# A change to a kernel

A Trainium2 kernel in raw Bass. Each change is traced through the code before it is run; then its result is given, and at the end why.

## The inputs

From the reference program:

~~~python
D_MODEL = 2048
BATCH = 1
SEQ = 256
DEPTH = 1
D_RNN = 2048
N_RNN_BLOCKS = 8
RNN_BLOCK = D_RNN // N_RNN_BLOCKS
CONV_WIDTH = 4
LRU_C = 8.0
N_Q_HEADS = 32
N_KV_HEADS = 4
HEAD_DIM = 64
Q_GROUP = N_Q_HEADS // N_KV_HEADS
WINDOW = 128
ATTN_BLOCK = 128
ROPE_THETA = 10000.0
D_FF = 4 * D_MODEL
RMS_EPS = 1e-6
NEG_INF = -1e30
IN_SPLITS = (D_RNN, D_RNN, N_Q_HEADS * HEAD_DIM, N_KV_HEADS * HEAD_DIM, N_KV_HEADS * HEAD_DIM, D_MODEL, D_MODEL)
IN_OFFSETS = tuple(int(o) for o in np.cumsum(IN_SPLITS)[:-1])
D_IN = int(sum(IN_SPLITS))
ATT_HEADS = 8
ATT_QK_DIM = 64
ATT_V_DIM = 2 * ATT_QK_DIM
D_ATT = ATT_HEADS * ATT_V_DIM
D_ATT_QK = ATT_HEADS * 2 * ATT_QK_DIM
Q_BLOCK = 128
D_SSM = D_MODEL // 2
SSM_GROUP = 16
SSM_GROUPS = D_SSM // SSM_GROUP
SSM_STATE = 64
DT_MIN = 1e-3
DT_MAX = 1e-1
IN_SIZES = (D_ATT_QK, D_ATT_QK, D_ATT, D_ATT, D_SSM, D_SSM, D_MODEL, D_MODEL)
N_IN = sum(IN_SIZES)
_drawn_inputs = setup_inputs
def setup_inputs(seed=0):
    out = dict(first_inputs(seed))
    for name, value in second_inputs(seed + 1).items():
        if name != "x":
            out[name + "_2"] = value
    return out
def setup_inputs(seed=0):
    import zlib
    import numpy as np
    out = dict(_drawn_inputs(seed))
    spreads = {}
    factors = {'b_rg_a': 8.0,
     'b_rg_x': 8.0,
     'attn_sinks': 3.726,
     'ln_gain_2': 8.0,
     'q_norm_gain_2': 8.0,
     'k_norm_gain_2': 8.0,
     'lambda_q1_2': 8.0,
     'lambda_k1_2': 8.0,
     'lambda_q2_2': 64.0,
     'lambda_k2_2': 64.0,
     'subln_gain_2': 64.0,
     'ssm_lambda_re_2': 64.0,
     'ssm_lambda_im_2': 64.0,
     'ssm_log_dt_2': 64.0,
     'ssm_b_re_2': 64.0,
     'ssm_b_im_2': 64.0,
     'ssm_c_re_2': 64.0,
     'ssm_c_im_2': 64.0,
     'ssm_d_2': 7.525,
     'w_glu_2': 3.001,
     'b_glu_2': 64.0}
    for name, (base, spread) in spreads.items():
        noise = np.random.default_rng([zlib.crc32(name.encode()), seed]).standard_normal(out[name].shape)
        drawn = base * np.exp(spread * noise) if base else spread * noise
        out[name] = __import__('jax').numpy.asarray(drawn.astype(out[name].dtype))
    for name, factor in factors.items():
        out[name] = (out[name] * factor).astype(out[name].dtype)
    return out
~~~

## The kernel

This version passes the check below. Parts that the changes do not touch are left out, as marked.

~~~python
from contextlib import ExitStack, contextmanager
import numpy as np
import concourse.bass as bass
from concourse import mybir
P = 128
F32 = mybir.dt.float32
F32R = mybir.dt.float32r
I32 = mybir.dt.int32
ALU = mybir.AluOpType
ACT = mybir.ActivationFunctionType
AX = mybir.AxisListType
ds = bass.ds
SEQ, D, DFF = 256, 2048, 8192
TT = SEQ // P
KT = D // P
NC = 512
QPC = NC // P
RING = 4
LEAD = RING - 1
NH = D // NC
EPS = 1e-6
# ... lines 22 to 30 left out
class Chain:
    def __init__(self, eng, sem):
        self.eng, self.sem, self.base, self.n, self.at, self.per = eng, sem, 0, 0, None, 0
    def mark(self, ins):
        ins.then_inc(self.sem, 1)
        self.n += 1
        return ins
    def wait(self):
        value = self.base + self.n
        self.eng.wait_ge(self.sem, value if self.at is None else self.at * self.per + value)
# ... lines 41 to 47 left out
        self.at, self.per, self.n = i, per, 0
# ... lines 49 to 51 left out
        self.at, self.n = None, 0
# ... lines 53 to 56 left out
    at, out = 0, {}
# ... lines 58 to 64 left out
def griffin_block_then_ssm_block(nc, a, inv_freq, out):
    with ExitStack() as ctx:
# ... lines 67 to 74 left out
        def sem(name):
            return ctx.enter_context(nc.semaphore(name))
        raw = sb("raw", [P, RING, 2, NC])
        w_hi = sb("w_hi", [P, RING, 2, NC], F32R)
        w_lo = sb("w_lo", [P, RING, 2, NC], F32R)
        h_hi = sb("h_hi", [P, KT, SEQ], F32R)
        h_lo = sb("h_lo", [P, KT, SEQ], F32R)
# ... lines 82 to 96 left out
        small = sb("small", [P, 64])
# ... lines 98 to 103 left out
        ssq = sb("ssq", [P, TT, NH])
# ... lines 105 to 122 left out
        acc = [ps(f"acc{n}", [P, 2 * NC]) for n in range(2)]
        tps = ps("tps", [P, 2 * NC])
# ... lines 125 to 128 left out
        hi_ready, lo_ready, pe_used = sem("hi_ready"), sem("lo_ready"), sem("pe_used")
        stg_ready, tps_ready, tps_hi = sem("stg_ready"), sem("tps_ready"), sem("tps_hi")
        tps_free = sem("tps_free")
        side_landed = sem("side_landed")
        mix_post_landed = sem("mix_post_landed")
        post_landed, lam_landed, b_landed = sem("post_landed"), sem("lam_landed"), sem("b_landed")
# ... lines 135 to 143 left out
        sq_ready, ms_ready, rstd_ready = sem("sq_ready"), sem("ms_ready"), sem("rstd_ready")
# ... lines 145 to 172 left out
        z2_ready, gated = sem("z2_ready"), sem("gated")
        y2_turned, y2_hi, y2_out = sem("y2_turned"), sem("y2_hi"), sem("y2_out")
        x_final = sem("x_final")
# ... lines 176 to 181 stand in the diff
        o_xr, o_yr, o_q = 0, D, 2 * D
        o_k = 3 * D
        o_gr = o_k + NC
        o_ga = o_gr + D
# ... lines 186 to 188 left out
        S = KT // 2
        K8 = 8
        PAIR = S + K8 // 2
        U_KV, U_QX = 0, 1
# ... lines 193 to 196 left out
        U_END = U_MLP + 8 * NH
        U_U = U_END
        U_ZS = U_U + 2
        U_Q = U_ZS + 2
        U_GLU = U_Q + 8
# ... lines 202 to 204 left out
        G_U, G_ZS, G_Q, G_GLU = U_U * S, U_ZS * S, U_Q * S, U_GLU * S
# ... lines 206 to 209 left out
        T_MIX = T_QX + NH
        T_MLP_IN = T_MIX + NH
        T_MLP = T_MLP_IN + NH
        T_N2 = T_MLP + 4 * NH
        T_A = T_N2 + NH
        T_B = T_A
        H_X, H_MIX, H_MLP_IN, H_MLP = 0, NH, 2 * NH, 3 * NH
        H_N2 = H_MLP + 4 * NH
# ... lines 218 to 274 left out
        rstd, half_rstd = small[:, 6:8], small[:, 10:12]
# ... lines 276 to 290 left out
        def _(sp):
            x_in = a["x"][0].rearrange("(t p) d -> p t d", p=P)
            x_view = slab_i[:, :, :].rearrange("p (t k) c -> p t (k c)", t=TT)
            def load(weights, col, k0, g, s):
                if not isinstance(g, int) or g >= RING:
                    sp.wait_ge(lo_ready, g - LEAD)
                src = weights[k0 * P:(k0 + 2) * P, col]
                sp.dma_start(raw[:, s % RING, :, :], src.rearrange("(t p) n -> p t n", p=P)).then_inc(raw_landed[s % RING], 16)
            def unit(weights, col, g0, k_tiles=KT, k0=0):
                for s in range(k_tiles // 2):
# ... lines 301 to 314 stand in the diff
                unit(w_in, ds(past(i, NC, o_xr), NC), past(i, 2 * S, (U_QX + 1) * S))
            with sp.Fori(1, 3) as i:
                for j in range(2):
                    unit(w_in, ds(past(i, 2 * NC, o_yr + j * NC), NC), past(i, 2 * S, (U_YR + j) * S))
            with sp.Fori(1, NH + 1) as i:
                for j, (w, o) in enumerate(((w_in, o_gr), (a["w_rnn_proj"][0], 0), (w_in, o_ga), (a["w_attn_proj"][0], 0))):
# ... lines 321 to 324 left out
            with sp.Fori(1, NH + 1) as f:
                for j in range(4):
                    unit(w_up, ds(past(f, D, j * NC), NC), past(f, 8 * S, (U_MLP + j) * S))
                for j in range(4):
                    for s in range(S):
                        sp.wait_ge(lo_ready, past(f, 8 * S, (U_MLP + 4 + j) * S + s - LEAD))
                        sp.dma_start(raw[:, s % RING, :, :],
                                     w_down[ds(past(f, D, 2 * s * P), 2 * P), j * NC:(j + 1) * NC]
                                     .rearrange("(t p) n -> p t n", p=P)).then_inc(raw_landed[s % RING], 16)
# ... lines 334 to 358 left out
        def _(pool):
# ... lines 360 to 388 left out
            def phase(f, j):
# ... lines 390 to 395 left out
                pool.wait_ge(ident_ready, 1)
                pool.dma_start(trig_dram[span(f, 8, j)].rearrange("o p c -> p (o c)"), table.rearrange("p n c -> p (n c)"))\
# ... lines 398 to 405 stand in the diff
                        for g, name in enumerate(("w_rg_a", "w_rg_x")):
                            for b in range(2):
# ... lines 408 to 441 left out
                    pool.wait_ge(pe_used, U_OUT * S)
                    pool.dma_start(slab_f[:, 0:8, :].rearrange("p k c -> p (k c)"),
                                   a["norm_mix_post"].broadcast_to([P, D])).then_inc(mix_post_landed, 16)
                    pool.wait_ge(pe_used, U_OUT * S + 4)
# ... lines 446 to 523 left out
        def _(act):
# ... lines 525 to 527 left out
            def split_hi(i, stride, const, j):
                act.wait_ge(raw_landed[j % RING], lin(i, stride // RING * 16, 16 * ((const + j) // RING + 1)))
                if i is not None or const + j >= RING:
                    act.wait_ge(pe_used, lin(i, stride, const + j - LEAD))
                nc.scalar.activation(w_hi[:, j % RING], raw[:, j % RING], ACT.Copy).then_inc(hi_ready, 1)
            def steps(i, stride, const, hooks=None, subgroups=S, start=0):
                for j in range(start, subgroups):
                    split_hi(i, stride, const, j + LEAD)
                    for f in (hooks or {}).get(j, []):
                        f()
            def unit_over(i, stride, const):
                act.wait_ge(pe_used, lin(i, stride, const + S))
            def evac_hi(dest, t_index, scale=1.0):
                act.wait_ge(tps_ready, t_index)
                settle()
                if isinstance(scale, float):
                    nc.scalar.activation(dest, feat(tps), ACT.Copy, scale=scale).then_inc(tps_hi, 1)
                    return
                for b in range(QPC):
                    ins = nc.scalar.activation(dest[:, b, :], tps[:, b * SEQ:(b + 1) * SEQ], ACT.Copy,
                                               scale=scale[:, b:b + 1])
                ins.then_inc(tps_hi, 1)
# ... lines 550 to 556 left out
            def x_high(c, t0, col, halves=(0, 1)):
                for half in halves:
                    if half:
                        act.wait_ge(tps_ready, t0 + c + 1)
                    else:
                        act.wait_ge(x_half, {0: 0, T_MLP_IN: NH, T_N2: 2 * NH}[t0] + c + 1)
# ... lines 563 to 569 stand in the diff
                else:
                    act.wait_ge(x_new, first_x + c + 1)
                for t in range(TT):
                    ins = nc.scalar.activation(e_tok[:, t, c * NC:(c + 1) * NC], x_tok[:, t, c * NC:(c + 1) * NC],
# ... lines 574 to 579 stand in the diff
                nc.scalar.activation(pi2[:, 1, :], pi2[:, 0, :], ACT.Sin, scale=0.5).then_inc(sin_ready, 1)
            def exponentials():
                act.wait_ge(lam_exp, 1)
                nc.scalar.activation(lam4[:, 2:4], lam4[:, 0:2], ACT.Exp)
                nc.scalar.activation(s5p[:, 2, :], s5p[:, 9, :], ACT.Exp).then_inc(lam_exp, 1)
                nc.scalar.activation(lru[:, 1, :], lru[:, 0, :], ACT.Exp, scale=-1.0).then_inc(e_lam_ready, 1)
            def row_copy(index):
                act.wait_ge(row_ready, index)
                nc.scalar.activation(row[:, :], side[0][:, 0:SEQ], ACT.Copy).then_inc(row_copied, 1)
            mix_gain = pt1[:, COL1["norm_mix_pre"]:COL1["norm_mix_pre"] + KT]
# ... lines 590 to 608 stand in the diff
                ins = nc.scalar.activation(v_tok[:, t, :], tok(acc[0])[:, t, SEQ:2 * SEQ], ACT.Copy, scale=rstd[:, t:t + 1])
            ins.then_inc(v_ready, 1)
            def attention(i, c):
                def q_copy():
# ... lines 613 to 616 left out
                    nc.scalar.activation(q_c, feat(tps), ACT.Copy).then_inc(tps_free, 1)
# ... lines 618 to 668 left out
            def gates(c):
# ... lines 670 to 674 left out
                for m in range(QPC):
                    nc.scalar.activation(r4[:, m, :], tps[:, m * SEQ:(m + 1) * SEQ], ACT.Tanh, scale=0.5,
                                         bias=half_b[:, c * QPC + m:c * QPC + m + 1])
                for m in range(QPC):
                    ins = nc.scalar.activation(i4[:, m, :], side[m // 2][:, m % 2 * SEQ:(m % 2 + 1) * SEQ], ACT.Tanh,
                                               scale=0.5, bias=half_b[:, KT + c * QPC + m:KT + c * QPC + m + 1])
# ... lines 681 to 692 left out
            def root(c):
                act.wait_ge(d_ready, c + 1)
                nc.scalar.activation(r4, r4, ACT.Sqrt).then_inc(root_ready, 1)
# ... lines 696 to 724 left out
            def mix_high(i, c):
                evac_hi(slab_dr[:, span(i, QPC, QPC * c, QPC), :], lin(i, 1, T_MIX + c + 1), 0.5)
# ... lines 727 to 735 left out
            def s5_trig_():
                act.wait_ge(s5_ang, 1)
                nc.scalar.activation(s5p[:, 3, :], s5p[:, 3, :], ACT.Exp)
                nc.scalar.activation(s5p[:, 5, :], s5p[:, 4, :], ACT.Sin, scale=0.5)
# ... lines 740 to 746 stand in the diff
                    if c == NH - 1 and t == 0:
                        act.wait_ge(acc_half, 1)
                    elif c == NH - 1:
                        unit_over(None, 0, u * S)
# ... lines 751 to 756 stand in the diff
                x_squares(0, first_x)
                x_high(1, t0, col)
                steps(None, 0, g0, None, 2, start=1)
                x_squares(1, first_x)
                steps(None, 0, g0, None, 3, start=2)
                x_high(2, t0, col)
# ... lines 763 to 770 left out
            def mlp_units(f, b):
                def whole_turns(j):
# ... lines 773 to 777 left out
                    nc.scalar.activation(k_round, k_round, ACT.Copy, bias=-ROUND).then_inc(k_ready, 1)
                def halves(j):
# ... lines 780 to 784 left out
                    nc.scalar.activation(table[:, 0, :], sq5, ACT.Copy, scale=-2.0, bias=1.0).then_inc(half_ready, 1)
# ... lines 786 to 793 left out
                for n in range(8):
# ... lines 795 to 807 left out
                    if n < 4:
                        unit_over(f, 8 * S, u * S)
                        act.wait_ge(stg_ready, lin(f, 4, T_MLP + 4 * b + n))
                        if n == 0 and f is None:
                            act.wait_ge(rstd_ready, 3)
                        for t in range(TT):
                            ins = nc.scalar.activation(tmp[:, t, :], tok(acc[u % 2])[:, t, :], ACT.Relu, scale=rstd[:, t:t + 1])
                        ins.then_inc(acc_free[u % 2], 1)
            mlp_units(None, 0)
# ... lines 817 to 826 stand in the diff
            def b_blocks(c):
                if c == 0:
                    act.wait_ge(b_bar_ready, 1)
                for n in range(2):
                    for g in range(2):
                        at = slice(64 * g, 64 * g + 64)
# ... lines 833 to 842 left out
            def c_copy(c):
                act.wait_ge(c_turned, c + 1)
                nc.scalar.activation(c_t[:, 0, :], tps[:, 2 * P:3 * P], ACT.Copy)
                nc.scalar.activation(c_t[:, 1:3, :], tps[:, 2 * P:4 * P].rearrange("p (n c) -> p n c", n=2), ACT.Copy,
                                     scale=-1.0).then_inc(c_copied, 1)
# ... lines 848 to 851 left out
            def z_tanh_(c):
                act.wait_ge(acc_free[(U_ZS + c) % 2], (U_ZS + c) // 2 + 1)
                nc.scalar.activation(z_th, z_lin, ACT.Tanh, scale=0.5).then_inc(tanh_ready, 1)
# ... lines 855 to 863 left out
            for c in range(8):
# ... lines 865 to 871 left out
                for t in range(TT):
                    ins = nc.scalar.activation(dg_tok[:, t, c * NC:(c + 1) * NC], tok(acc[u % 2])[:, t, :], ACT.Copy,
                                               scale=rstd[:, t:t + 1])
# ... lines 875 to 880 left out
            for c in range(2):
# ... lines 882 to 885 left out
                for m in range(QPC):
                    ins = nc.scalar.activation(rec4[:, m, :], acc[(U_GLU + c) % 2][:, m * SEQ:(m + 1) * SEQ], ACT.Tanh,
                                               scale=0.5, bias=half_glu[:, c * QPC + m:c * QPC + m + 1])
# ... lines 889 to 891 left out
            def qk_copy(i):
                act.wait_ge(qk_turned, i + 1)
                for n in range(2):
                    ins = nc.scalar.activation(qk_c[:, 2 * n:2 * n + 2, :], feat(tps)[:, 2 * n:2 * n + 2, :], ACT.Copy,
                                               scale=gains2[:, n:n + 1])
# ... lines 897 to 961 left out
        def _(dve):
            chain = Chain(dve, v_chain)
            V = nc.vector
            def split_lo(i, stride, const, j):
                dve.wait_ge(hi_ready, lin(i, stride, const + j + 1))
                V.tensor_tensor(w_lo[:, j % RING], raw[:, j % RING], w_hi[:, j % RING].bitcast(F32), ALU.subtract)\
                    .then_inc(lo_ready, 1)
            def steps(i, stride, const, hooks=None, subgroups=S, start=0, ahead=None):
                for j in range(start, subgroups):
                    for f in (ahead or {}).get(j, []):
                        f()
                    split_lo(i, stride, const, j + LEAD)
                    for f in (hooks or {}).get(j, []):
                        f()
            def unit_over(i, stride, const):
                dve.wait_ge(pe_used, lin(i, stride, const + S))
            def evac_lo(hi, lo, hi_index, scale=1.0):
                dve.wait_ge(tps_hi, hi_index)
                if isinstance(scale, float):
                    V.scalar_tensor_tensor(lo, feat(tps), scale, hi.bitcast(F32), ALU.mult, ALU.subtract)\
                        .then_inc(tps_free, 1)
# ... lines 983 to 986 left out
                ins.then_inc(tps_free, 1)
            def mean_square(columns, sq_index):
                dve.wait_ge(sq_ready, sq_index)
                if columns > 1:
                    chain.link(V.tensor_reduce(small[:, 8:10], ssq[:, :, 0:columns], AX.X, ALU.add))
                    src = small[:, 8:10]
                else:
                    src = ssq[:, :, 0]
# ... lines 995 to 1005 stand in the diff
                chain.link(V.scalar_tensor_tensor(r, k, -PI_A, x, ALU.mult, ALU.add))
                chain.link(V.scalar_tensor_tensor(r, k, -PI_B, r, ALU.mult, ALU.add))
                chain.link(V.scalar_tensor_tensor(r, k, -PI_C, r, ALU.mult, ALU.add))
                return V.tensor_scalar(r, r, SAFE_PI, -SAFE_PI, ALU.min, ALU.max)
            def x_low(c, hi_index, col, halves=(0, 1)):
# ... lines 1011 to 1020 stand in the diff
                            ins.then_inc(x_half_lo, 1)
                        elif b == 3:
                            ins.then_inc(tps_free, 1)
            def rotary_angles():
# ... lines 1025 to 1034 left out
                chain.wait()
# ... lines 1036 to 1038 left out
            def cosines():
# ... lines 1040 to 1044 left out
                dve.wait_ge(rstd_ready, 1)
# ... lines 1046 to 1049 left out
            def lambdas():
# ... lines 1051 to 1061 left out
                chain.wait()
# ... lines 1063 to 1084 left out
            def rotate(bank, heads, t, dest, twice):
# ... lines 1086 to 1092 left out
                for d in dest:
                    chain.mark(V.tensor_tensor(d[:, :, 0, :], xc[:, :, 0, :], xs[:, :, 1, :], ALU.subtract))
                    ins = V.tensor_tensor(d[:, :, 1, :], xc[:, :, 1, :], xs[:, :, 0, :], ALU.add)
                    if d is not dest[-1] or not twice:
                        chain.mark(ins)
# ... lines 1098 to 1113 stand in the diff
            for t in range(TT):
                both = stg[:, t, :].rearrange("p (h e u f) -> p h e u f", e=2, u=2, f=32)
                ins = rotate(tok(acc[0]), 4, t, [both[:, :, e] for e in range(2)], t == TT - 1)
# ... lines 1117 to 1129 left out
            def attention(i, c):
# ... lines 1131 to 1140 left out
                def totals(p):
# ... lines 1142 to 1144 left out
                    V.reciprocal(of[:, :, 10:12], of[:, :, 8:10]).then_inc(total_ready, 1)
                def y_lo(p):
                    at = span(i, QPC, QPC * c + p)
                    hi, lo = (s[:, at, :].rearrange("p o (t c) -> p (o t) c", t=TT) for s in (slab_fr, slab_hr))
                    dve.wait_ge(att_hi, lin(i, 4, 4 * c + p + 1))
                    V.tensor_tensor(lo, y_banks, hi.bitcast(F32), ALU.subtract).then_inc(att_out, 1)
# ... lines 1151 to 1270 left out
            def b_bar():
                dve.wait_ge(b_landed, 64)
                dve.wait_ge(pe_used, U_OUT * S)
# ... lines 1274 to 1283 left out
                chain.wait()
                V.memset(v_tok[:, 0, :], 0.0).then_inc(b_bar_ready, 1)
            def out_gained(c, tiles=slice(0, TT)):
                u = U_OUT + c
                at = slice(c * NC, (c + 1) * NC)
                ins = V.tensor_tensor(e_tok[:, tiles, at], tok(acc[u % 2])[:, tiles, :],
                                      post[:, 0:1, at].broadcast_to([P, tiles.stop - tiles.start, NC]), ALU.mult)
                if tiles.stop == TT:
                    ins.then_inc(acc_free[u % 2], 1)
                else:
                    chain.mark(ins)
# ... lines 1295 to 1306 stand in the diff
            def residual(c, scaled):
                at = slice(c * NC, (c + 1) * NC)
                for t in range(TT):
                    ins = V.scalar_tensor_tensor(x_tok[:, t, at], scaled[:, t, at], rstd[:, t:t + 1], x_tok[:, t, at],
                                                 ALU.mult, ALU.add)
                ins.then_inc(x_new, 1)
            def first_residual(scaled):
                for at, done in ((slice(0, SEQ), x_first), (slice(SEQ, NC), x_new)):
                    for t in range(TT):
                        ins = V.scalar_tensor_tensor(x_tok[:, t, at], scaled[:, t, at], rstd[:, t:t + 1], x_tok[:, t, at],
                                                     ALU.mult, ALU.add)
# ... lines 1318 to 1325 stand in the diff
                steps(None, 0, g0, None, 1)
                if scaled is e_tok:
                    dve.wait_ge(acc_free[(U_OUT + NH - 1) % 2], (U_OUT + NH - 1) // 2 + 1)
                    chain.wait()
                residual(3, scaled)
                steps(None, 0, g0, None, 2, start=1)
                x_low(2, hi_index, col)
                steps(None, 0, g0, None, 4, start=2)
                x_low(3, hi_index, col)
# ... lines 1335 to 1342 stand in the diff
            dve.sem_inc(stg_ready, NH)
            def gained(c):
                u = U_END - 4 + c
                at = slice(c * NC, (c + 1) * NC)
# ... lines 1347 to 1357 left out
            def mlp_units(f, b):
                for n in range(8):
# ... lines 1360 to 1373 left out
                    if n == 7 and b == NH - 1:
# ... lines 1375 to 1377 left out
                        for t, pe_over in enumerate((lambda: dve.wait_ge(acc_half, 2), lambda: unit_over(f, 8 * S, (U_END - 1) * S))):
# ... lines 1379 to 1391 left out
                    elif b == 0:
                        unit_over(f, 8 * S, u * S)
                        V.tensor_copy(e_tok[:, :, at], tok(acc[u % 2])).then_inc(acc_free[u % 2], 1)
                    else:
                        unit_over(f, 8 * S, u * S)
                        dve.wait_ge(acc_free[u % 2], lin(f, 4, u // 2 - 3))
                        V.tensor_tensor(e_tok[:, :, at], e_tok[:, :, at], tok(acc[u % 2]), ALU.add).then_inc(acc_free[u % 2], 1)
            mlp_units(None, 0)
# ... lines 1400 to 1407 stand in the diff
            steps(None, 0, G_U, start=5)
            dve.wait_ge(rstd_ready, 5)
            V.tensor_scalar(half_rstd, rstd, 0.5, None, ALU.mult)
# ... lines 1411 to 1413 left out
            def u_out(c):
                unit_over(None, 0, G_U + c * S)
                V.tensor_tensor(u_feat[:, c * QPC:(c + 1) * QPC, :], feat(acc[(U_U + c) % 2]), rows, ALU.mult)\
                    .then_inc(acc_free[(U_U + c) % 2], 1)
            def z_out(c):
# ... lines 1419 to 1421 left out
                V.tensor_tensor(z_lin, feat(acc[(U_ZS + c) % 2]), rows, ALU.mult).then_inc(acc_free[(U_ZS + c) % 2], 1)
# ... lines 1423 to 1566 left out
            for i in range(NH):
                steps(None, 0, G_A + PAIR * i, beside[2 * i])
                steps(None, 0, G_A + PAIR * i + S, beside[2 * i + 1], 4)
                dve.wait_ge(pe_used, G_A + PAIR * (i + 1))
# ... lines 1571 to 1573 left out
            def merge(i, c):
                steps(i, PAIR, G_B + PAIR * c + S, None, 4)
                dve.wait_ge(pe_used, lin(i, PAIR, G_B + PAIR * c + PAIR))
# ... lines 1577 to 1581 left out
            def merged_low(i, c):
                at = span(i, QPC, QPC * c, QPC)
                dve.wait_ge(tps_hi, lin(i, 1, H_B + c + 1))
                V.scalar_tensor_tensor(slab_gr[:, at, :], feat(tps), 0.5, slab_dr[:, at, :].bitcast(F32),
                                       ALU.mult, ALU.subtract).then_inc(tps_free, 1)
# ... lines 1587 to 1592 left out
            for c in range(NH):
# ... lines 1594 to 1596 left out
                if c == NH - 1:
                    dve.wait_ge(acc_half, 3)
                    V.tensor_tensor(x_tok[:, 0, at], x_tok[:, 0, at], tok(acc[(U_O + c) % 2])[:, 0, :], ALU.add).then_inc(x_final, 1)
                    unit_over(None, 0, G_O + c * S)
                    V.tensor_tensor(x_tok[:, 1, at], x_tok[:, 1, at], tok(acc[(U_O + c) % 2])[:, 1, :], ALU.add).then_inc(x_final, 1)
                    break
                unit_over(None, 0, G_O + c * S)
                V.tensor_tensor(x_tok[:, :, at], x_tok[:, :, at], tok(acc[(U_O + c) % 2]), ALU.add).then_inc(x_final, 1)
                if c < NH - 2:
                    dve.wait_ge(x_final, c + 1)
                    dve.sem_inc(acc_free[(U_O + c) % 2], 1)
# ... lines 1608 to 1615 stand in the diff
                    pe.wait_ge(acc_free[par], lin(i, u_stride // 2, u // 2))
# ... lines 1617 to 1622 stand in the diff
                            o = acc[par][:, t * NC:(t + 1) * NC]
                            c = slice(t * P, (t + 1) * P)
                            for e in range(2):
                                wh, wl = w_hi[:, s % RING, e, :], w_lo[:, s % RING, e, :]
                                T.matmul(o, hi[:, 2 * s + e, c], wh, start=False, stop=False)
                                T.matmul(o, hi[:, 2 * s + e, c], wl, start=False, stop=False)
                                ins = T.matmul(o, lo[:, 2 * s + e, c], wh, start=False, stop=e == 1)
                            ins.then_inc((acc_half, pe_used)[t], 1)
                        break
                    for e in range(2):
                        k = 2 * s + e
                        first, last = k == 0, k == k_tiles - 1
                        wh, wl = w_hi[:, s % RING, e, :], w_lo[:, s % RING, e, :]
                        if by_feature:
                            for m in range(QPC):
                                o = acc[par][:, m * SEQ:(m + 1) * SEQ]
                                c = slice(m * P, (m + 1) * P)
                                T.matmul(o, wh[:, c], hi[:, k, :], start=first and m % 2 == 0, stop=False,
                                         skip_group_check=True)
                                T.matmul(o, wh[:, c], lo[:, k, :], start=False, stop=False, skip_group_check=True)
                                ins = T.matmul(o, wl[:, c], hi[:, k, :], start=False, stop=last, skip_group_check=True)
                        else:
                            for t in range(TT):
                                o = acc[par][:, t * NC:(t + 1) * NC]
                                c = slice(t * P, (t + 1) * P)
                                T.matmul(o, hi[:, k, c], wh, start=first, stop=False)
                                T.matmul(o, hi[:, k, c], wl, start=False, stop=False)
                                ins = T.matmul(o, lo[:, k, c], wh, start=False, stop=last)
                        if e == 1:
                            ins.then_inc(pe_used, 1)
                        for f in hooks.get(k, []):
                            f()
            def turn(i, stride, t_index, blocks=QPC):
                pe.wait_ge(stg_ready, lin(i, stride, t_index + 1))
                if i is not None or t_index:
                    pe.wait_ge(tps_free, lin(i, stride, t_index))
# ... lines 1659 to 1663 left out
            def keep_turning(times):
                for n in range(times):
                    T.transpose(side[1][:, n % 4 * P:(n % 4 + 1) * P], ident[:, :], ident[:, :])
            def turn_x(c, t0, first_x):
                if first_x is None:
                    pe.wait_ge(x_landed[c], 16)
                elif c:
                    pe.wait_ge(x_new, first_x + c + 1)
                if t0 or c >= 2:
                    pe.wait_ge(tps_free, t0 + max(c - 1, 0))
                for half, done in enumerate((x_half, tps_ready)):
                    if c == 0 and first_x is not None:
                        pe.wait_ge(x_new if half else x_first, first_x + 1 if half else first_x // NH + 1)
                    for t in range(TT):
                        for b in (2 * half, 2 * half + 1):
                            ins = T.transpose(x_bank(c, b)[:, t * P:(t + 1) * P],
                                              x_tok[:, t, c * NC + b * P:c * NC + (b + 1) * P], ident[:, :])
                    ins.then_inc(done, 1)
            pe.wait_ge(ident_ready, 1)
            def turn_rows(n):
                pe.wait_ge(rows_landed[n], 16 * len((OTHER_ROWS, SECOND_ROWS)[n]))
# ... lines 1685 to 1698 stand in the diff
                    ins = T.matmul(side[0][:, t * P:(t + 1) * P], rstd[:, t:t + 1].broadcast_to([P, P]), ident[:, :],
                                   start=True, stop=True)
                ins.then_inc(row_ready, 1)
            def turn_gain():
                pe.wait_ge(gain_landed, 16)
                T.transpose(acc[1][:, 0:KT], stg[0:KT, 0, 0:P], ident[0:KT, 0:KT]).then_inc(pt_ready, 1)
            keep_turning(10)
# ... lines 1706 to 1716 stand in the diff
                    if p == 0:
                        pe.wait_ge(tps_free, lin(i, 1, c + T_QX + 1))
                    else:
# ... lines 1720 to 1748 left out
            pe.wait_ge(tps_free, T_K + 1)
# ... lines 1750 to 1776 left out
            def mix_unit(i, c, n, hooks=None):
                hi, lo = ((h_hi, h_lo), (slab_er, slab_ir), (h_hi, h_lo), (slab_fr, slab_hr))[n]
# ... lines 1779 to 1787 left out
            for c in range(NH):
                unit(None, 0, (U_OUT + c) * S, 0, U_OUT + c, slab_dr, slab_gr,
                     hooks={5: [lambda: turn(None, 0, T_MIX + NH - 1)]} if c == 0 else None,
                     before={6: [lambda: pe.wait_ge(tps_free, T_MIX + NH)]} if c == 0 else None, halves=c == NH - 1)
            keep_turning(WARM[0])
            turn_x(0, T_MLP_IN, 0)
            def mlp_units(f, b):
# ... lines 1795 to 1812 stand in the diff
                    ins = T.transpose(tps[:, n * P:(n + 1) * P], v_tok[:, 0, n * P:(n + 1) * P], ident[:, :])
                ins.then_inc(b_turned, 1)
            def turn_c(c):
# ... lines 1816 to 1819 left out
            def bu_pair(n):
                if n == 0:
                    pe.wait_ge(row_copied, 2)
                    pe.wait_ge(acc_free[U_U % 2], U_U // 2 + 1)
# ... lines 1824 to 1927 left out
            for c in range(NH):
                unit(None, 0, G_O + c * S, 0, U_O + c, slab_dr, slab_gr,
                     hooks={5: [lambda: turn(None, 0, T_B + NH - 1)]} if c == 0 else None,
                     before={6: [lambda: pe.wait_ge(tps_free, T_B + NH)]} if c == 0 else None, halves=c == NH - 1)
# ... lines 1932 to 1951 left out
~~~

## The check

Each version is built for the chip and then run in the instruction-level simulator with its race detector on. The run must end, and the outputs must be finite and agree with the reference within bounds. A version can fail by a data race, a semaphore race, a deadlock, NaN or inf, wrong values, a read of memory that it has not written, or a refusal by the build. The simulator fills memory that was never written with NaN and refuses most reads of bytes that still belong to an earlier tile. The race detector takes semaphore waits and drains, with what follows from them, as order. Queue order serves between TensorE's matmuls and transposes, except in the row-tile case below; on another engine it does not order a compute instruction's write after an earlier compute instruction's read, whatever the distance. It also counts as data races, when nothing orders them, two engines on one PSUM bank and 32-partition quadrant, reads included; two matmuls from different row tiles of one tiling mode into one bank and quadrant; and two Pool instructions in which different Q7 cores both read or both write the same 16 partitions, the cores being counted from each operand's start partition. A wait on an engine's compute instruction covers its earlier compute instructions. Most reads of SBUF or PSUM bytes last written under another tensor's name are refused, padding included.

## Change 1, to the kernel above

~~~diff
--- before.py
+++ after.py
@@ -176,6 +176,7 @@
         x_half, x_half_hi, e_final = sem("x_half"), sem("x_half_hi"), sem("e_final")
         x_half_lo = sem("x_half_lo")
         x_first, acc_half, sq_part = sem("x_first"), sem("acc_half"), sem("sq_part")
+        part_ms, root_ms = sem("part_ms"), sem("root_ms")
         w_in, w_up, w_down = a["w_in"][0], a["w_mlp_up"][0], a["w_mlp_down"][0]
         w_in2, w_glu = a["w_in_2"][0], a["w_glu_2"][0]
         w_patt, w_pssm, w_out2 = a["w_proj_att_2"][0], a["w_proj_ssm_2"][0], a["w_out_2"][0]
@@ -301,14 +302,15 @@
                     load(weights, col, k0 + 2 * s, g0 + s, s)
             def past(i, stride, const):
                 return i * stride + (const - stride)
-            for c in range(NH):
+            def load_x(c):
                 at = slice(c * NC, (c + 1) * NC)
                 sp.dma_start(x_view[:, :, at], x_in[:, :, at]).then_inc(x_landed[c], 16)
-                if c < LEAD:
-                    load(w_in, slice(o_k, o_k + NC), 2 * c, U_KV * S + c, c)
-            for s in range(LEAD, S):
+            for s in range(S):
+                if s in (0, 1, 3):
+                    load_x(min(s, 2))
                 load(w_in, slice(o_k, o_k + NC), 2 * s, U_KV * S + s, s)
                 if s == LEAD:
+                    load_x(3)
                     load_rows(sp, SECOND_ROWS, 1, rows_landed[1])
             with sp.Fori(1, NH + 1) as i:
                 unit(w_in, ds(past(i, NC, o_q), NC), past(i, 2 * S, U_QX * S))
@@ -398,8 +400,8 @@
                     .then_inc(table_stored, 16)
                 if j < 8 * NH - 1:
                     pool.wait_ge(table_stored, lin(f, 128, 16 * j + 16))
-            for n in range(5):
-                pool.wait_ge(ms_ready, n + 1)
+            for n in range(0, 5, 2):
+                pool.wait_ge(ms_ready, n // 2 + 1)
                 pool.tensor_tensor(small[:, 6:8], small[:, 4:6], neg_half[:, 0:2], ALU.pow).then_inc(rstd_ready, 1)
                 if n == 0:
                     def load_rg(c):
@@ -563,7 +565,10 @@
                     for b in (2 * half, 2 * half + 1):
                         at = c * QPC + b
                         ins = nc.scalar.activation(h_hi[:, at, :], x_bank(c, b), ACT.Copy, scale=col[:, at:at + 1])
-                    ins.then_inc((x_half_hi, tps_hi)[half], 1)
+                        if half == 0:
+                            ins.then_inc(x_half_hi, 1)
+                        elif b == 3:
+                            ins.then_inc(tps_hi, 1)
             def x_squares(c, first_x):
                 if first_x is None:
                     act.wait_ge(x_landed[c], 16)
@@ -574,6 +579,15 @@
                                                ACT.Square, accum_out=ssq[:, t, c:c + 1])
                 if c == NH - 1:
                     ins.then_inc(sq_ready, 1)
+            def root_table():
+                nc.scalar.activation(small[:, 16:18], small[:, 4:6], ACT.Sqrt)
+            def root_mean_square(sq_index, index):
+                act.wait_ge(part_ms, index)
+                act.wait_ge(sq_ready, sq_index)
+                for t in range(TT):
+                    ins = nc.scalar.activation(small[:, 14 + t:15 + t], ssq[:, t, NH - 1:NH], ACT.Sqrt, scale=1.0 / D,
+                                               bias=small[:, 12 + t:13 + t])
+                ins.then_inc(root_ms, 1)
             def rotary_sines():
                 act.wait_ge(ang_ready, 1)
                 nc.scalar.activation(sinb[:, :, :], pi2[:, 0, :], ACT.Sin)
@@ -590,19 +604,20 @@
             act.wait_ge(pt_ready, 1)
             nc.scalar.activation(pt1[:, 0:KT], acc[1][:, 0:KT], ACT.Copy).then_inc(cols_ready, 1)
             act.wait_ge(cols_ready, 1)
-            for half in range(2):
-                x_high(0, 0, mix_gain, (half,))
-                split_hi(None, 0, 0, half)
+            split_hi(None, 0, 0, 0)
+            x_high(0, 0, mix_gain)
+            split_hi(None, 0, 0, 1)
             x_high(1, 0, mix_gain)
             split_hi(None, 0, 0, 2)
             hooks = {s: [lambda c=s - 1: x_squares(c, None)] for s in range(1, 5)}
             hooks[2].append(lambda: pt_copy_(0))
             hooks[3].append(lambda: pt_copy_(1))
             hooks[6] = [rotary_sines]
-            for c in range(2, NH):
-                x_high(c, 0, mix_gain)
-                steps(None, 0, U_KV * S, hooks, c - 1, start=c - 2)
-            steps(None, 0, U_KV * S, hooks, start=2)
+            steps(None, 0, U_KV * S, hooks, 1)
+            x_high(2, 0, mix_gain)
+            steps(None, 0, U_KV * S, hooks, 3, start=1)
+            x_high(3, 0, mix_gain)
+            steps(None, 0, U_KV * S, hooks, start=3)
             unit_over(None, 0, U_KV * S)
             act.wait_ge(rstd_ready, 1)
             for t in range(TT):
@@ -740,7 +755,7 @@
                 nc.scalar.activation(s5p[:, 6, :], s5p[:, 4, :], ACT.Sin).then_inc(s5_trig, 1)
             for c in range(NH):
                 u = U_OUT + c
-                steps(None, 0, u * S, ({3: [lambda: mix_high(None, NH - 1)]}, {5: [s5_trig_]}, None, None)[c])
+                steps(None, 0, u * S, ({3: [lambda: mix_high(None, NH - 1)]}, {5: [s5_trig_]}, None, {4: [root_table]})[c])
                 if c < NH - 1:
                     unit_over(None, 0, u * S)
                 for t in range(TT):
@@ -751,6 +766,7 @@
                     ins = nc.scalar.activation((tmp, tmp2)[c % 2][:, t, :], tok(acc[u % 2])[:, t, :], ACT.Square,
                                                accum_out=ssq[:, t, c:c + 1])
                 ins.then_inc(sq_ready, 1)
+            root_mean_square(5, 1)
             def x_beside(t0, col, first_x, g0):
                 x_high(0, t0, col)
                 steps(None, 0, g0, None, 1)
@@ -817,10 +833,12 @@
             with act.Fori(0, NH - 1) as f:
                 with chain.loop(f, NH - 1, 32):
                     mlp_units(f, 1)
+            root_table()
             for t in range(TT):
                 act.wait_ge(e_final, t + 1)
                 ins = nc.scalar.activation(tmp[:, t, :], e_tok[:, t, 3 * NC:], ACT.Square, accum_out=ssq[:, t, 3:4])
             ins.then_inc(sq_ready, 1)
+            root_mean_square(7, 2)
             x_beside(T_N2, pt2[:, COL2["ln_gain_2"]:COL2["ln_gain_2"] + KT], NH, G_U)
             steps(None, 0, G_U, start=5)
             row_copy(2)
@@ -995,11 +1013,10 @@
                 V.tensor_scalar(small[:, 4:6], src, 1.0 / D, EPS, ALU.mult, ALU.add).then_inc(ms_ready, 1)
             def mean_square_part():
                 chain.link(V.tensor_reduce(small[:, 12:14], ssq[:, :, 0:NH - 1], AX.X, ALU.add))
-                chain.mark(V.tensor_scalar(small[:, 12:14], small[:, 12:14], 1.0 / D, EPS, ALU.mult, ALU.add))
-            def last_mean_square(sq_index):
-                dve.wait_ge(sq_ready, sq_index)
-                chain.wait()
-                V.scalar_tensor_tensor(small[:, 4:6], ssq[:, :, NH - 1], 1.0 / D, small[:, 12:14], ALU.mult, ALU.add).then_inc(ms_ready, 1)
+                V.tensor_scalar(small[:, 12:14], small[:, 12:14], 1.0 / D, EPS, ALU.mult, ALU.add).then_inc(part_ms, 1)
+            def root_out(index):
+                dve.wait_ge(root_ms, index)
+                V.reciprocal(rstd, small[:, 14:16]).then_inc(rstd_ready, 1)
             def reduce_angle(x, k, r):
                 chain.link(V.tensor_scalar(k, x, 1.0 / TWO_PI, ROUND, ALU.mult, ALU.add))
                 chain.link(V.tensor_scalar(k, k, ROUND, None, ALU.subtract))
@@ -1011,10 +1028,10 @@
                 for half in halves:
                     if half:
                         dve.wait_ge(tps_hi, hi_index + c + 1)
-                    else:
-                        dve.wait_ge(x_half_hi, {H_X: 0, H_MLP_IN: NH, H_N2: 2 * NH}[hi_index] + c + 1)
                     for b in (2 * half, 2 * half + 1):
                         at = c * QPC + b
+                        if half == 0:
+                            dve.wait_ge(x_half_hi, 2 * ({H_X: 0, H_MLP_IN: NH, H_N2: 2 * NH}[hi_index] + c) + b + 1)
                         ins = V.scalar_tensor_tensor(h_lo[:, at, :], x_bank(c, b), col[:, at:at + 1],
                                                      h_hi[:, at, :].bitcast(F32), ALU.mult, ALU.subtract)
                         if half == 0:
@@ -1098,16 +1115,17 @@
                 return ins
             mix_gain = pt1[:, COL1["norm_mix_pre"]:COL1["norm_mix_pre"] + KT]
             dve.wait_ge(cols_ready, 1)
-            for half in range(2):
-                x_low(0, H_X, mix_gain, (half,))
-                split_lo(None, 0, 0, half)
+            split_lo(None, 0, 0, 0)
+            x_low(0, H_X, mix_gain)
+            split_lo(None, 0, 0, 1)
             x_low(1, H_X, mix_gain)
             split_lo(None, 0, 0, 2)
             hooks = {4: [rotary_angles], 5: [lambda: mean_square(NH, 1)], 7: [cosines]}
-            for c in range(2, NH):
-                x_low(c, H_X, mix_gain)
-                steps(None, 0, U_KV * S, hooks, c - 1, start=c - 2)
-            steps(None, 0, U_KV * S, hooks, start=2)
+            steps(None, 0, U_KV * S, hooks, 1)
+            x_low(2, H_X, mix_gain)
+            steps(None, 0, U_KV * S, hooks, 3, start=1)
+            x_low(3, H_X, mix_gain)
+            steps(None, 0, U_KV * S, hooks, start=3)
             dve.sem_inc(stg_ready, NH)
             dve.wait_ge(v_ready, 1)
             chain.wait()
@@ -1295,12 +1313,12 @@
             for c in range(NH):
                 u = U_OUT + c
                 steps(None, 0, u * S, ({3: [lambda: mix_low(None, NH - 1)]}, {2: [s5_angles]}, {2: [s5_coefficients]}, {2: [b_bar]})[c])
-                dve.wait_ge(sq_ready, c + 2)
                 dve.wait_ge(mix_post_landed, 16)
                 if c < NH - 1:
+                    dve.wait_ge(sq_ready, c + 2)
                     out_gained(c)
                 else:
-                    last_mean_square(5)
+                    dve.wait_ge(acc_half, 1)
                     out_gained(c, slice(0, 1))
                 if c == NH - 2:
                     mean_square_part()
@@ -1318,8 +1336,9 @@
                     ins.then_inc(done, 1)
             def x_beside(scaled, hi_index, col, g0, second):
                 first_residual(scaled)
-                x_low(0, hi_index, col)
+                x_low(0, hi_index, col, (0,))
                 residual(1, scaled)
+                x_low(0, hi_index, col, (1,))
                 second()
                 x_low(1, hi_index, col)
                 residual(2, scaled)
@@ -1335,8 +1354,9 @@
                 steps(None, 0, g0, None, 5, start=4)
             dve.wait_ge(acc_free[0], U_MLP // 2)
             dve.wait_ge(acc_free[1], U_MLP // 2)
+            dve.wait_ge(post_landed, 80)
+            root_out(1)
             dve.wait_ge(rstd_ready, 2)
-            dve.wait_ge(post_landed, 80)
             x_beside(e_tok, H_MLP_IN, pt2[:, COL2["norm_mlp_pre"]:COL2["norm_mlp_pre"] + KT], U_MLP * S,
                      lambda: out_gained(NH - 1, slice(1, TT)))
             mean_square(NH, 6)
@@ -1400,8 +1420,8 @@
             with dve.Fori(0, NH - 2) as f:
                 mlp_units(f, 1)
             mlp_units(None, NH - 1)
-            last_mean_square(7)
             last_gained(1)
+            root_out(2)
             dve.wait_ge(rstd_ready, 4)
             x_beside(post, H_N2, pt2[:, COL2["ln_gain_2"]:COL2["ln_gain_2"] + KT], G_U, last_lo)
             mean_square(NH, 8)
@@ -1608,8 +1628,18 @@
         @block.tensor
         def _(pe):
             T = nc.tensor
+            def products(par, k, wait, part, w, by_feature, starts=False):
+                wait()
+                if by_feature:
+                    for m in range(QPC):
+                        ins = T.matmul(acc[par][:, m * SEQ:(m + 1) * SEQ], w[:, m * P:(m + 1) * P], part[:, k, :],
+                                       start=starts and m % 2 == 0, stop=False, skip_group_check=True)
+                else:
+                    for t in range(TT):
+                        ins = T.matmul(acc[par][:, t * NC:(t + 1) * NC], part[:, k, t * P:(t + 1) * P], w, start=starts, stop=False)
+                return ins
             def unit(i, g_stride, g0, u_stride, u, hi, lo, by_feature=False, hooks=None, before=None, k_tiles=KT,
-                     halves=False):
+                     halves=False, by_product=None):
                 par = u % 2
                 hooks, before = hooks or {}, before or {}
                 if i is not None or u >= 2:
@@ -1617,6 +1647,19 @@
                 for s in range(k_tiles // 2):
                     for f in before.get(s, []):
                         f()
+                    if by_product and s < 2:
+                        hi_waits, lo_waits = by_product
+                        ks, at = (2 * s, 2 * s + 1), s % RING
+                        pe.wait_ge(hi_ready, g0 + s + 1)
+                        for k in ks:
+                            products(par, k, hi_waits[k], hi, w_hi[:, at, k % 2, :], by_feature, starts=k == 0)
+                        pe.wait_ge(lo_ready, g0 + s + 1)
+                        for k in ks:
+                            products(par, k, hi_waits[k], hi, w_lo[:, at, k % 2, :], by_feature)
+                        for k in ks:
+                            ins = products(par, k, lo_waits[k], lo, w_hi[:, at, k % 2, :], by_feature)
+                        ins.then_inc(pe_used, 1)
+                        continue
                     pe.wait_ge(lo_ready, lin(i, g_stride, g0 + s + 1))
                     if halves and s == k_tiles // 2 - 1:
                         for t in range(TT):
@@ -1685,14 +1728,17 @@
                 T.transpose(acc[1][:, (1 - n) * NC:(1 - n) * NC + P], stg[:, n, 0:P], ident[:, :]).then_inc(pt_ready, 1)
             def x_as_it_comes(t0, first_x):
                 half0 = {0: 0, T_MLP_IN: NH, T_N2: 2 * NH}[t0]
+                hi0 = {0: H_X, T_MLP_IN: H_MLP_IN, T_N2: H_N2}[t0]
                 at = {2 * c: [lambda c=c: pe.wait_ge(x_half_lo, 2 * (half0 + c + 1))] for c in range(1, NH)}
-                at[0] = [lambda: pe.wait_ge(x_half_lo, 2 * half0 + 1)]
                 for c in range(NH):
-                    at[2 * c + 1] = [lambda c=c: pe.wait_ge(tps_free, t0 + c + 1)]
-                    turned = c + 2 if first_x is None else c + 1
-                    if turned < NH:
-                        at[2 * c + 1].append(lambda turned=turned: turn_x(turned, t0, first_x))
-                return at, [lambda: pe.wait_ge(x_half_lo, 2 * half0 + 2)]
+                    at[2 * c + 1] = [lambda c=c: pe.wait_ge(tps_free, t0 + c + 1)] if c else []
+                    if c + 1 < NH:
+                        at[2 * c + 1].append(lambda c=c: turn_x(c + 1, t0, first_x))
+                hi_waits = [lambda k=k: pe.wait_ge(x_half_hi, 2 * half0 + k + 1) for k in range(2)]
+                hi_waits += [lambda: pe.wait_ge(tps_hi, hi0 + 1)] * 2
+                lo_waits = [lambda k=k: pe.wait_ge(x_half_lo, 2 * half0 + k + 1) for k in range(2)]
+                lo_waits += [lambda: pe.wait_ge(tps_free, t0 + 1)] * 2
+                return at, (hi_waits, lo_waits)
             def rstd_row(index):
                 pe.wait_ge(rstd_ready, index)
                 for t in range(TT):
@@ -1706,11 +1752,9 @@
             turn_gain()
             keep_turning(8)
             turn_x(0, 0, None)
-            keep_turning(6)
-            turn_x(1, 0, None)
-            before, second_k = x_as_it_comes(0, None)
-            unit(None, 0, U_KV * S, 0, U_KV, h_hi, h_lo, hooks={0: second_k, 4: [lambda: turn_rows(0)], 6: [lambda: turn_rows(1)]},
-                 before=before)
+            before, by_product = x_as_it_comes(0, None)
+            unit(None, 0, U_KV * S, 0, U_KV, h_hi, h_lo, hooks={4: [lambda: turn_rows(0)], 6: [lambda: turn_rows(1)]},
+                 before=before, by_product=by_product)
             pe.wait_ge(cols_ready, 3)
             def attention(i, c):
                 def scores(p):
@@ -1795,18 +1839,19 @@
                 for n in range(8):
                     hooks = {5: [lambda c=n - 1: turn(f, 4, T_MLP + 4 * b + c)]} if 1 <= n <= 4 else None
                     before = {6: [lambda: pe.wait_ge(tps_free, lin(f, 4, T_MLP + 4 * b + 4))]} if n == 4 else None
+                    by_product = None
                     if n == 0 and b == 0:
-                        before, second_k = x_as_it_comes(T_MLP_IN, 0)
-                        hooks = {0: second_k}
+                        before, by_product = x_as_it_comes(T_MLP_IN, 0)
                     hi, lo = (h_hi, h_lo) if n < 4 else (slab_dr, slab_gr)
                     unit(f, 8 * S, (U_MLP + 8 * b + n) * S, 8, U_MLP + 8 * b + n, hi, lo, hooks=hooks, before=before,
-                         halves=n == 7 and b == NH - 1)
+                         halves=n == 7 and b == NH - 1, by_product=by_product)
             for b in range(NH):
                 mlp_units(None, b)
             keep_turning(WARM[1])
             turn_x(0, T_N2, NH)
-            before, second_k = x_as_it_comes(T_N2, NH)
-            unit(None, 0, G_U, 0, U_U, h_hi, h_lo, by_feature=True, hooks={0: second_k, 14: [lambda: rstd_row(5)]}, before=before)
+            before, by_product = x_as_it_comes(T_N2, NH)
+            unit(None, 0, G_U, 0, U_U, h_hi, h_lo, by_feature=True, hooks={14: [lambda: rstd_row(5)]}, before=before,
+                 by_product=by_product)
             def turn_b(c):
                 pe.wait_ge(b_ready, c + 1)
                 for n in range(2):
~~~

### Trace

1. The hunks in order.
- New semaphores `part_ms`, `root_ms`.
- SP: loads of x reordered among the first weight loads (`x_landed`, `raw_landed`).
- Pool: the `pow` loop runs n = 0, 2, 4 and waits `ms_ready` ≥ 1, 2, 3; it writes `small[:, 6:8]`.
- ACT `x_high`: `x_half_hi` now gains 1 per block in half 0.
- ACT `root_table` (reads `small[:, 4:6]`, writes `small[:, 16:18]`) and `root_mean_square` (reads `ssq[:, t, 3]`, `small[:, 12:14]`, writes `small[:, 14:16]`).
- ACT prologue reordered; `root_table` hooked at step 4 of the last out unit and called after the MLP loop; `root_mean_square(5, 1)` and `(7, 2)`.
- DVE: `mean_square_part` increments `part_ms`; `last_mean_square` removed; `root_out` writes `rstd`.
- DVE `x_low`: the wait on `x_half_hi` moves inside the b loop, with doubled counts.
- DVE prologue reordered; out loop waits `acc_half` for c = 3; `x_beside` splits `x_low(0)`; `root_out(1)`, `root_out(2)`.
- PE: `products`, the `by_product` path for s < 2, new `x_as_it_comes`, `turn_x(1)` moved into `before[1]`.

2. Counts of `ms_ready` and `rstd_ready`. `ms_ready` increments left: `mean_square(NH, 1)`, `(NH, 6)`, `(NH, 8)`, giving 1, 2, 3, which match `n // 2 + 1`. `rstd_ready` runs Pool 1, `root_out(1)` 2, Pool 3, `root_out(2)` 4, Pool 5. Pool's second increment needs `mean_square(NH, 6)`, which DVE issues after `dve.wait_ge(rstd_ready, 2)`; the third needs `mean_square(NH, 8)`, issued after the wait for 4. Each value has one source.

3. SP order. s = 0 loads x0 then w0, s = 1 loads x1 then w1, s = 2 loads w2, s = 3 loads x2, then w3, then x3. `load` waits only for g ≥ 4, so all four x chunks are issued without blocking. Each has its own `x_landed[c]`.

4. Counts of `x_half_hi`. ACT adds 2 per chunk: b = 0 gives 2(h + c) + 1, b = 1 gives 2(h + c) + 2, with h = 0, 4, 8. DVE waits `2 * (h + c) + b + 1`: 1 and 2 for c = 0, 7 and 8 for c = 3, 9 and 10 for the first MLP chunk. PE's `hi_waits` ask `2 * half0 + k + 1`, the same numbers. The counts agree.

5. What the finer wait lets overlap. First trip, c = 0, half 0. ACT issues the copy of `x_bank(0, 0)` (increment to 1), then the copy of `x_bank(0, 1)` (increment to 2). DVE waits for 1 and reads `x_bank(0, 0)` in `scalar_tensor_tensor(h_lo[:, 0, :], x_bank(c, b), ...)`. ACT's read of `x_bank(0, 1)` waits only on `x_half`, and DVE's read of block 0 waits only on ACT's first copy. Nothing orders DVE's read of block 0 against ACT's read of block 1. Before the change DVE waited for the increment after both copies.

6. Do blocks 0 and 1 share a bank? The definition of `x_bank` is left out. The printed lines bound it: `turn_x` transposes into `x_bank(c, b)[:, t * P:(t + 1) * P]` for t = 0, 1, so it is PSUM with SEQ = 256 fp32 columns, 1 KiB, half of a 2 KiB bank, on 128 partitions. PSUM tensors printed are `acc[0]`, `acc[1]`, `tps` at two banks each, and `side[0]`, `side[1]` holding two SEQ blocks each (`side[m // 2][:, m % 2 * SEQ:...]`), eight banks in all. `tps` is addressed as `tps[:, b * SEQ:(b + 1) * SEQ]`, which puts b = 0, 1 in one bank and b = 2, 3 in the next. The passing code hands off per half, lets PE write half 1 while ACT reads half 0, and keeps two chunks (eight blocks) live, since `turn_x` for c = 2 waits only `tps_free` ≥ 1. With `acc[0]` accumulating, at most six banks remain for eight blocks, so blocks are packed two to a bank, and the pairing that keeps PE's half-1 writes clear of ACT's half-0 reads is b = 0 with b = 1. The Trainium skill, PSUM — Partial Sum Buffer, states that a ScalarE read and a VectorE read on one bank and quadrant collide even on disjoint columns, and the check counts reads too. The pair in step 5 is such a conflict, at the first chunk and at all twelve.

7. Is the prologue free of deadlock up to that point? ACT `split_hi(0)` needs only `raw_landed[0]` ≥ 16; `x_high(0)` needs `x_half` ≥ 1 from `turn_x(0, 0, None)`, which needs `x_landed[0]`. DVE `split_lo(0)` needs `hi_ready` ≥ 1. All are met, so the overlap is reached. Further on, `turn_x(1)` in `before[1]` waits only `x_landed[1]`. Step s = 1 needs `hi_ready` ≥ 2, which ACT gives before `x_high(1)`, `lo_ready` ≥ 2 and `tps_free` ≥ 1, both given before `x_low(1)`. `turn_x(2)` at s = 3 waits `tps_free` ≥ 1; ACT has issued `split_hi` 3 before `x_high(2)`. `turn_x(3)` at s = 5 precedes `x_high(3)`, whose earlier `split_hi` 5 needs `pe_used` ≥ 2. No cycle forms.

8. Accumulation in `products`. `starts=k == 0` is passed only in the first `w_hi` pass of s = 0, once per token bank, or at m = 0, 2 by feature. Three products per k remain: hi·wh, hi·wl, lo·wh. `pe_used` gains 1 per s on the last matmul, and matmuls complete in order per the Trainium skill, TensorE: Matmul & The Clock Gate. Hooks at k < 4 are skipped by `continue`, and the calls keep only k = 4, 6, 14.

9. `root_table`. `small[:, 4:6]` was written by `mean_square(NH, 1)`; ACT waited `rstd_ready` ≥ 1, which follows it through Pool. The next write, `mean_square(NH, 6)`, waits `sq_ready` ≥ 6 on a later ACT instruction, which covers the read. The second call follows ACT's wait for `rstd_ready` ≥ 3. Any other users of `small[:, 14:18]` would stand in left-out lines.

10. `root_mean_square`. It waits `part_ms` for the bias and `sq_ready` ≥ 5 or 7 for its own accumulator write. It forms sqrt(ssq/D + part), and `root_out` takes the reciprocal after `root_ms`. The second `part_ms` increment depends on a call in left-out lines. In the out loop for c = 3, DVE now waits `acc_half` ≥ 1 only, and ACT's `Square` of token 0 waits the same value: both read bank 0 of `acc[1]` unordered, since the removed `sq_ready` ≥ 5 wait was what separated them. This is a second bank conflict, met later.

11. Weighing. The ACT and DVE reads of one `x_bank` bank are unordered on every schedule and come at the first chunk; they rest on a bank layout inferred from printed sizes. The unordered reads of `acc[1]` token 0 after `acc_half` ≥ 1 rest wholly on printed lines and follow. Counts and accumulation hold. The forecast is a data race by PSUM bank conflict.

Verdict before the run: it fails with a data race (chance of passing: 3 in 100).

### Result

The version failed with a data race.

~~~text
PsumBankConflict: PSUM bank conflict (core 0): DVE READ(tps) and the earlier Activation READ(tps) both use PSUM bank 4, partitions 0-31, and nothing orders them: the earlier instruction is Activation instruction #9 and engine DVE is only synchronized with Activation instructions through #8.
Prior Instruction I-2341 : ACT Activation out=[dt.float32r@h_hi_set+256:[[4096, 128], [1, 256]]] in=[dt.float32@tps_set+256:[[1024, 128], [1, 256]], 0, dt.float32@pt1_set+1:[[128, 128], [1, 1]], 0] func=ActivationFunctionType.Copy  update:S[x_half_hi]++1
Current Instruction I-5747 : DVE TensorScalarPtr wait:S[x_half_hi]>=1 out=[dt.float32r@h_lo_set:[[4096, 128], [1, 256]]] in=[dt.float32@tps_set:[[1024, 128], [1, 256]], dt.float32@pt1_set:[[128, 128], [1, 1]], dt.float32@h_hi_set:[[4096, 128], [1, 256]]] op0=AluOpType.mult reverse0=False op1=AluOpType.subtract reverse1=False apply_transpose=False is_tensor_scalar_addr=False is_scalar_tensor_tensor=True is_tensor_tensor_scan=False negate_second_output=False  update:S[x_half_lo]++1
~~~

## Trying a fix

Steps 5 and 6 found this: DVE I-5747 waits `x_half_hi` ≥ 1 and reads block 0 of `tps`, while ACT I-2341 (instruction #9), updating `x_half_hi`, reads block 1 at `tps_set+256`, both in bank 4. Step 10 found the twin on `acc[1]` token 0; both are mended.

~~~diff
--- before.py
+++ after.py
@@ -177,5 +177,5 @@
         x_half_lo = sem("x_half_lo")
         x_first, acc_half, sq_part = sem("x_first"), sem("acc_half"), sem("sq_part")
-        part_ms, root_ms = sem("part_ms"), sem("root_ms")
+        part_ms, root_ms, sq_first = sem("part_ms"), sem("root_ms"), sem("sq_first")
         w_in, w_up, w_down = a["w_in"][0], a["w_mlp_up"][0], a["w_mlp_down"][0]
         w_in2, w_glu = a["w_in_2"][0], a["w_glu_2"][0]
@@ -766,4 +766,6 @@
                     ins = nc.scalar.activation((tmp, tmp2)[c % 2][:, t, :], tok(acc[u % 2])[:, t, :], ACT.Square,
                                                accum_out=ssq[:, t, c:c + 1])
+                    if c == NH - 1 and t == 0:
+                        ins.then_inc(sq_first, 1)
                 ins.then_inc(sq_ready, 1)
             root_mean_square(5, 1)
@@ -1029,8 +1031,8 @@
                     if half:
                         dve.wait_ge(tps_hi, hi_index + c + 1)
+                    else:
+                        dve.wait_ge(x_half_hi, 2 * ({H_X: 0, H_MLP_IN: NH, H_N2: 2 * NH}[hi_index] + c + 1))
                     for b in (2 * half, 2 * half + 1):
                         at = c * QPC + b
-                        if half == 0:
-                            dve.wait_ge(x_half_hi, 2 * ({H_X: 0, H_MLP_IN: NH, H_N2: 2 * NH}[hi_index] + c) + b + 1)
                         ins = V.scalar_tensor_tensor(h_lo[:, at, :], x_bank(c, b), col[:, at:at + 1],
                                                      h_hi[:, at, :].bitcast(F32), ALU.mult, ALU.subtract)
@@ -1319,5 +1321,5 @@
                     out_gained(c)
                 else:
-                    dve.wait_ge(acc_half, 1)
+                    dve.wait_ge(sq_first, 1)
                     out_gained(c, slice(0, 1))
                 if c == NH - 2:
~~~

DVE now waits 2(h + c + 1), ACT's count after both copies of half 0, so no two engines read that bank together; PE keeps its finer waits. `sq_first` rises once, after ACT's `Square` of token 0, which itself waited `acc_half`, so DVE's gain follows both. No wait cycle appears, since ACT needs nothing from that gain before it raises `sq_first`. Any left-out users of `small[:, 14:18]`, a left-out second `part_ms` increment and the new product order remain the risks. Chance of passing: 80 in 100.

The patched version passed the check.

The run confirms that the check accepts both orders; neither hunk was run alone, and the patched version was not run on a chip. The patch cures the fault. It gives up DVE's overlap with ACT inside half 0 and the overlap of DVE's gain of token 0 with ACT's `Square` of token 0, while PE keeps its per-block waits. "`acc[1]` token 0" in the cause is false: SP's printed loops give 29 units before the out units, so the last is number 32, on `acc[0]`.

## Why change 1 failed

The rule is the check's: two engines on one PSUM bank and quadrant race unless ordered, reads included. The Trainium skill, PSUM — Partial Sum Buffer, agrees. Before the change, one increment of `x_half_hi` followed both copies of a half, and DVE's wait for `sq_ready` ≥ 5 followed both `Square` reads of the last out unit.

A chip would be harmed: that page reports overlapping ScalarE and VectorE reads of disjoint columns in one bank raising `PSUM_COLLISION` and returning wrong data.

The trace in hindsight. One detail is false: steps 10 and 11 name `acc[1]` for the last out unit. SP's printed loops load 1 + 8 + 4 + 16 = 29 units before the out units, numbered from 0, so that unit is number 32 and `acc[u % 2]` is `acc[0]`; the two reads of its token 0 are unordered all the same. Steps 5 and 6 decided the case and hold. Step 6 rested on the left-out `x_bank`; the message settles the pairing for c = 0, while "at all twelve" chunks was not shown by a run. Step 10's second conflict was not run alone; the patched version orders it with `sq_first`. Steps 9 and 10 left open any other users of `small[:, 14:18]` and the second `part_ms` increment; the patched version keeps the left-out lines and passes, so the check accepts them.

To carry over. When a handoff between two engines on a PSUM tensor is split into finer waits, or a wait is moved to an earlier semaphore, check whether any access that the first engine still has to make falls in the same 2 KiB bank and quadrant as an access that the new wait releases on the second. Reads by two engines of disjoint columns in one bank and quadrant still need ordering.
